# A change to a kernel

A Trainium2 kernel in raw Bass. Each change is traced through the code before it is run; then its result is given, and at the end why.

## The inputs

From the reference program:

~~~python
D_MODEL = 1024
BATCH = 1
SEQ = 512
DEPTH = 2
N_MEM = 256
RMS_EPS = 1e-6
N_SUBNORMS = 6
ML_HEADS = 4
ML_QK_DIM = D_MODEL // 2 // ML_HEADS
ML_V_DIM = D_MODEL // ML_HEADS
ML_CHUNK = 64
ML_GATE_CAP = 15.0
ML_IN_WIDTH = 2 * ML_HEADS * ML_QK_DIM + 2 * D_MODEL + 2 * ML_HEADS
SB_HEADS = 16
SB_HEAD_DIM = D_MODEL // SB_HEADS
SB_BLOCK = 128
XA_HEADS = 4
XA_HEAD_DIM = D_MODEL // XA_HEADS
D_FF = -(-8 * D_MODEL // (3 * 256)) * 256
N_ML_LAYERS = (DEPTH + 1) // 2
N_SB_LAYERS = DEPTH // 2
DEPTH_2 = 1
N_META = 16
HGRN_HEAD_V = 128
HGRN_WIDTH = D_MODEL // 2
HGRN_HEADS = HGRN_WIDTH // HGRN_HEAD_V
HGRN_EXPAND = 128
HGRN_KDIM = HGRN_HEADS * HGRN_EXPAND
CHUNK = 64
POOL_WINDOWS = (2, 4, 8, 16)
POOL_GROUPS = len(POOL_WINDOWS)
POOL_WIDTH = D_MODEL // 2
POOL_GROUP_DIM = POOL_WIDTH // POOL_GROUPS
D_FF_2 = 2816
CONV_WIDTH = 3
EPS = 1e-6
LOG_FLOOR = 1e-30
SPLITS = (HGRN_KDIM, HGRN_KDIM, HGRN_WIDTH, HGRN_WIDTH, POOL_WIDTH, D_MODEL, D_MODEL)
def setup_inputs(seed=0):
    out = dict(first_inputs(seed))
    for name, value in second_inputs(seed + 1).items():
        if name != "x":
            out[name + "_2"] = value
    return out
def setup_inputs(seed=0):
    import zlib
    import numpy as np
    out = dict(_drawn_inputs(seed))
    spreads = {}
    factors = {'ml_head_gain': 2.762,
     'meta_tokens_2': 2.862,
     'mix_norm_post_2': 3.044,
     'hgrn_out_norm_2': 5.481,
     'pool_scale_2': 4.024,
     'ffn_norm_post_2': 3.34,
     'ffn_conv_b_2': 8.0}
    for name, (base, spread) in spreads.items():
        noise = np.random.default_rng([zlib.crc32(name.encode()), seed]).standard_normal(out[name].shape)
        drawn = base * np.exp(spread * noise) if base else spread * noise
        out[name] = __import__('jax').numpy.asarray(drawn.astype(out[name].dtype))
    for name, factor in factors.items():
        out[name] = (out[name] * factor).astype(out[name].dtype)
    return out
~~~

## The kernel

This version passes the check below. Parts that the changes do not touch are left out, as marked.

~~~python
from contextlib import ExitStack
import numpy as np
import concourse.bass as bass
from concourse import mybir
from concourse.alu_op_type import AluOpType as ALU
F32 = mybir.dt.float32
F32R = mybir.dt.float32r
I32 = mybir.dt.int32
ACT = mybir.ActivationFunctionType
AX = mybir.AxisListType
P = 128
D = 1024
DT = D // P
S = 512
META = 16
N = S + META
# ... lines 17 to 23 left out
SB_H, SB_D = 16, 64
XA_H, XA_D = 4, 256
# ... lines 26 to 29 left out
RING = 4
# ... lines 31 to 50 left out
class Signal:
    def __init__(self, sem):
        self.sem, self.n = sem, 0
    def up(self, by=1):
        self.n += by
        return self.sem, by
    def now(self):
        return self.sem, self.n
    def at(self, n):
        return self.sem, n
# ... lines 61 to 63 left out
        self.at = -(-nc.sbuf_base // 64) * 64
    def place(self, name, shape, dt=F32, over=None):
        size = 4 * int(np.prod(shape[1:]))
        at = self.at if over is None else over
# ... lines 68 to 71 left out
CONST = {}
_at = 0
for _n, _w in (("ident", P), ("ones", P), ("neg_ones", P), ("neg_suffix", P), ("causal", P), ("strict", P),
               ("neg_fill", P), ("sel", ML_H * P), ("reset", N),
# ... lines 76 to 81 left out
def shape_constants():
# ... lines 83 to 85 left out
    put("ident", s == t)
    put("ones", 1.0)
    put("neg_ones", -1.0)
    put("neg_suffix", np.where(s >= t, -1.0, 0.0))
    put("causal", t >= s)
    put("strict", t > s)
    put("neg_fill", np.where(t > s, 0.0, -1e30))
# ... lines 93 to 96 left out
    for n, b in enumerate(LEVELS):
# ... lines 98 to 103 left out
ONE = [(META, N)]
TWO = [(0, HALF), (HALF, N)]
WIDE = [(0, S)]
MEM_PART = [(0, MEM)]
XS = slice(META, N)
G0 = META - 4
GW = N - G0
# ... lines 111 to 116 stand in the diff
    assert units.shape[0] == UNITS
    ctx = ExitStack()
    with ctx:
        pe, act, dve, pool, sp = nc.tensor, nc.scalar, nc.vector, nc.gpsimd, nc.sync
        m = Map(nc)
        sb = m.place
        sem = lambda name: Signal(ctx.enter_context(nc.semaphore(name)))
        x = sb("x", [P, DT, N])
        y_wide = m.at
        u_hi = sb("u_hi", [P, DT, N], F32R)
        u_lo = sb("u_lo", [P, DT, N], F32R)
# ... lines 128 to 151 left out
        ps = ctx.enter_context(nc.psum_tensor("ps", [P, 8, 512], F32))
        def area(at, *shape):
            size = int(np.prod(shape))
            assert at + size <= ARENA
            v = arena[:, at:at + size]
            if len(shape) == 2:
                return v.rearrange("p (a b) -> p a b", b=shape[1])
            if len(shape) == 3:
                return v.rearrange("p (a b c) -> p a b c", b=shape[1], c=shape[2])
            return v
        def halves(name, at, *shape):
            assert at + int(np.prod(shape)) <= ARENA
            v = sb(name, [P, *shape], F32R, over=arena_at + 4 * at)
            return v[(slice(None),) * (1 + len(shape))]
        tmp = area(tmp_at, 4, N)
        const = lambda name: consts[:, slice(*CONST[name])]
        ident, ones = const("ident"), const("ones")
# ... lines 169 to 174 left out
        ones_row = lambda n: const("ones")[0:n, 0:1].broadcast_to([n, S])
        flat = ps[:, :, :].rearrange("p b n -> p (b n)")
        ml_qT, ml_kT, ml_og = area(0, 4, S), area(2048, 4, S), area(8192, 8, S)
        ml_v = area(12288, 4, D)
        M_bc, floor_bc = area(16384, 4, S), area(18432, 4, S)
        gw, gb = area(20480, DT, 36), area(20480 + DT * 36, 4)
        sel_all = area(20480 + DT * 36 + 4, ML_H * P)
        gw_hi, gw_lo = (halves(f"gw{n}", 21504 + n * DT * 36, DT, 36) for n in range(2))
# ... lines 183 to 185 left out
        ml_w = area(4096, 2, SPAN)
        ml_h = area(22528, 4, S)
        den = [acc[:, 0:S], rstd_y[:, 0:S]]
        y_mix = area(0, 8, S)
        mem_in = area(4096, DT, MEM)
        m_hi, m_lo = halves("m_hi", 6144, DT, MEM), halves("m_lo", 8192, DT, MEM)
        rstd_m, m_sum, m_sq = tmp[:, 3, 0:MEM], tmp[:, 2, 0:MEM], tmp[:, 0:2, 0:MEM]
        xa_kT, xa_v, xa_qT = area(10240, DT, MEM), area(12288, 2, D), area(14336, 8, S)
        Pn, pT = area(3072, 8, MEM), area(5120, 4, S)
# ... lines 195 to 206 stand in the diff
        f, vp, q_hg, iT, g_hg = (proj[:, 4 * n:4 * n + 4, :] for n in range(5))
        flat_hn = lambda n: area(n * HN, HN)
        kT_hg, aT_hg, low_f = area(5 * HN, 4, N), area(6 * HN, 4, N), area(6 * HN, HN)
        work = 7 * HN
        masks = area(work, len(LEVELS), P).bitcast(I32)
        reset, inv = area(work + 896, N), area(work + 896 + N, 4, META)
        pool_w_sb = area(work + 1488, 4, P)
        bufs, _a = {}, work + 2000
        for name, size in (("e0", 1024), ("e1", 1024), ("a0", 1024), ("a1", 1024), ("sc", 1024), ("state", 512),
                           ("i_tok", 512), ("k_tok", 512), ("k_s", 1024)):
            bufs[name] = area(_a, size)
# ... lines 218 to 223 left out
        low = vecs[:, len(VEC) * DT + 4 * HALF_VEC["lower"]:len(VEC) * DT + 4 * HALF_VEC["lower"] + 4]
        sg = area(7 * HN, 16, N)
        y_mix2 = area(2 * DT * N, DT, N)
        landed = [sem(f"unit_landed{j}") for j in range(LAND)]
        unit_hi, unit_lo, unit_done = sem("unit_hi"), sem("unit_lo"), sem("unit_multiplied")
        x_loaded = [sem(f"x_loaded{n}") for n in range(DT // 2)]
        vecs_loaded, consts_loaded, gates_loaded, mem_loaded, mix_loaded, stored = (
            sem(n) for n in ("vecs_loaded", "consts_loaded", "gates_loaded", "mem_loaded", "mix_loaded", "out_stored"))
        full = [sem(f"bank{b}_full") for b in range(8)]
        emptied = [sem(f"bank{b}_emptied") for b in range(8)]
        act_own, dve_own, pool_own = sem("act_own"), sem("dve_own"), sem("pool_own")
        eps_set = sem("eps_set")
        x_new, u_hi_at, u_lo_at, x_sq, x_sum, rstd_at = (sem(n) for n in ("x_new", "u_hi", "u_lo", "x_squared", "x_summed", "rstd"))
        y_sum, rstd_y_at = sem("y_summed"), sem("rstd_y")
        mem_hi_at, mem_lo_at, mem_sq_at, mem_sum_at, rstd_m_at = (sem(n) for n in ("mem_hi", "mem_lo", "mem_squared", "mem_summed", "rstd_mem"))
        o_hi_at, o_lo_at = sem("mixed_hi"), sem("mixed_lo")
        ml_gate_v, ml_gate_s, ml_gw_hi, ml_gw_lo = (sem(n) for n in ("ml_gate_dve", "ml_gate_act", "ml_gw_hi", "ml_gw_lo"))
        ml_og_at, ml_arg, ml_exp, ml_s, ml_den, ml_h_at, ml_sq, ml_r, ml_gated, ml_scaled = (
# ... lines 242 to 249 stand in the diff
            sem(n) for n in ("hg_qk", "hg_i", "hg_k_copied", "hg_args", "hg_exp_k", "hg_exp_q", "hg_keys", "hg_queries", "hg_scores", "hg_i_tok",
                             "hg_k_tok", "hg_state", "hg_ends", "hg_o", "hg_o_squared", "hg_rstd", "hg_gated"))
        sg_at, z_at, b_hi_at, b_lo_at = (sem(n) for n in ("sg", "z", "branch_hi", "branch_lo"))
        holder = {}
        ready_at, emptied_at, emptied_by, banks_at = {}, {}, {}, {}
        def holds(name, banks, ready):
            s = emptied[banks[0]]
            s.n += 1
            ready_at[name], emptied_at[name], emptied_by[name], banks_at[name] = ready, (s.sem, s.n), (s.sem, 1), banks
            for b in banks:
                holder[b] = emptied_at[name]
        def u_rhs(k, c0, c1):
            return u_hi[:, k, c0:c1], u_lo[:, k, c0:c1]
# ... lines 263 to 268 left out
        def u_tok(k, b):
            cols = slice(META + b * P, META + (b + 1) * P)
            return u_hi[:, k, cols], u_lo[:, k, cols]
# ... lines 272 to 277 left out
        def tensor_engine():
# ... lines 279 to 283 left out
            def tile(u, q, k, rhs, parts, banks, first, last):
# ... lines 285 to 287 left out
                hi = w_hi[:, u % RING, q * P:(q + 1) * P]
                lo = w_lo[:, u % RING, q * P:(q + 1) * P]
                for h, (w, which) in enumerate(((hi, 0), (hi, 1), (lo, 0))):
# ... lines 291 to 358 left out
            def mlstm():
# ... lines 360 to 418 left out
                pe.wait_ge(*o_lo_at.at(8))
                outputs("ml_out", SQUARE, u_rhs, ONE, four)
            def attend_memory(l):
# ... lines 422 to 437 left out
                for i in range(2):
# ... lines 439 to 449 left out
                    for j in range(2):
                        h, B0 = 2 * i + j, 4 * j
                        pe.wait_ge(*xa_p.at(4 * l + h + 1))
                        for n in range(2):
                            await_empty([B0 + 2 + n])
                            for b in range(4):
                                ins = pe.transpose(ps[:, B0 + 2 + n, b * P:(b + 1) * P], Pn[:, 4 * j + b, n * P:(n + 1) * P], ident)
# ... lines 457 to 489 left out
            def stick_breaking():
                head(3, "sb_q", SQUARE, four, 3)
                outputs("sb_q", SQUARE, u_rhs, ONE, four, 3)
                outputs("sb_k", SQUARE, u_rhs, ONE, four)
                columns("sb", rstd[:, XS], 4, 7)
                by_token("sb_v", u_tok, 4)
                await_empty(range(8))
# ... lines 497 to 552 stand in the diff
                of_tile = lambda v, h, c: v[:, (h * nt + c) * T:(h * nt + c + 1) * T]
                levels = [B for B in LEVELS if B <= T]
                before = (0, 4, 11)[n_pass]
                if n_pass == 0:
                    await_empty(range(8))
                pe.wait_ge(*hg_qk.at(n_pass + 1))
                for c in range(nt):
# ... lines 560 to 577 left out
                for c in range(nt):
                    t = tiles_before + c
                    for bank, src, waits in ((4, o_hg, (hg_i.at(n_pass + 1), hg_it.at(t))), (5, ac[0], (hg_ke.at(2 * n_pass + 1), hg_kt.at(t)))):
                        for w_ in waits:
                            pe.wait_ge(*w_)
                        for h in range(HG_H):
                            ins = pe.transpose(ps[0:T, bank, h * P:(h + 1) * P], of_tile(src, h, c), ident)
# ... lines 585 to 605 left out
            def mix():
# ... lines 607 to 626 left out
                pe.wait_ge(*o_lo_at.at(24))
# ... lines 628 to 639 left out
        def scalar_engine():
            table = act.preload_act_table_set
            def hi_to(n):
                while unit_hi.n < min(n, UNITS):
# ... lines 644 to 647 left out
                    act.activation(w_hi[:, u % RING, :], w_land[:, u % LAND, :], ACT.Copy).then_inc(*unit_hi.up())
            def rsqrt_mean(name, parts, width, dst, raised):
                for b, (c0, c1) in enumerate(parts):
                    act.wait_ge(*ready_at[name, b])
                    act.activation(dst[:, c0:c1], ps[:, banks_at[name, b][0], 0:c1 - c0], ACT.Ln, bias=eps[:, 0:1],
                                   scale=1.0 / width).then_inc(*emptied_by[name, b])
# ... lines 654 to 656 left out
                act.activation(dst[:, a:z], dst[:, a:z], ACT.Exp, scale=-0.5).then_inc(*raised.up())
            def norm_step(n, k):
# ... lines 659 to 664 left out
                act.activation(u_hi[:, k, a:z], x[:, k, a:z], ACT.Copy, scale=col(gain, k)).then_inc(*u_hi_at.up())
# ... lines 666 to 690 left out
            def tokens(name, b, g, v_tok):
                act.wait_ge(*ready_at[name, g, b])
                act.activation(v_tok[:, b, g * 4 * P:(g + 1) * 4 * P], ps[:, 4 * g + b, :], ACT.Copy,
                               scale=rT[:, b:b + 1]).then_inc(*emptied_by[name, g, b])
            def mlstm():
# ... lines 696 to 749 left out
                for h in range(ML_H):
                    act.wait_ge(*ready_at["ml_bc", h, 1])
                    act.activation(floor_bc[:, h, :], ps[:, banks_at["ml_bc", h, 1][0], :], ACT.Copy).then_inc(*emptied_by["ml_bc", h, 1])
                for i in range(2):
                    for j in range(2):
                        h = 2 * i + j
                        act.wait_ge(*ml_arg.at(h + 1))
                        act.activation(ml_w[:, j, :], ml_w[:, j, :], ACT.Exp, scale=-1.0).then_inc(*ml_exp.up())
                    for j in range(2):
                        h, B0 = 2 * i + j, 3 * j
                        act.wait_ge(*ready_at["ml_den", h])
                        if i:
                            act.wait_ge(*o_lo_at.at(2 * h - 2))
                        act.activation(den[j], ps[:, B0, :], ACT.Abs).then_inc(*emptied_by["ml_den", h])
# ... lines 764 to 768 left out
                        act.activation(den[j], ps[:, 6 + j, :], ACT.Ln, bias=eps[:, 0:1], scale=1.0 / ML_DV).then_inc(*emptied_by["ml_ss", h])
                        act.wait_ge(*emptied_at["ml_ss", h])
                        act.activation(den[j], den[j], ACT.Exp, scale=-0.5).then_inc(*ml_r.up())
                    for n in range(4):
                        kk = 4 * i + n
                        act.wait_ge(*ml_scaled.at(kk + 1))
                        act.activation(u_hi[:, kk, XS], ml_h[:, n, :], ACT.Copy).then_inc(*o_hi_at.up())
                memory_load(0)
                y_out(0, "ml_out", SQUARE, y_mix, ONE, lambda o: memory_steps(0, o))
            def memory_load(l):
                act.wait_ge(*o_lo_at.at(8 * l + 8))
                act.dma_start(mem_in, memT.rearrange("(k p) n -> p k n", p=P)).then_inc(*mem_loaded.up(16))
            def memory_steps(l, o):
                if not 3 <= o < 7:
                    return
                for k in (2 * o - 6, 2 * o - 5):
                    if k == 0:
                        act.wait_ge(*mem_loaded.at(16 * (l + 1)))
                    act.activation(m_hi[:, k, :], mem_in[:, k, :], ACT.Copy, scale=col("mem", k)).then_inc(*mem_hi_at.up())
# ... lines 788 to 790 left out
            def attend_memory(l):
                n = 3 * l + 1
                scale = XA_D ** -0.5
# ... lines 794 to 812 left out
                for i in range(2):
                    for j in range(2):
# ... lines 815 to 818 left out
                        for b in range(4):
                            ins = act.activation(Pn[:, 4 * j + b, :], ps[:, B0 + b // 2, (b % 2) * MEM:(b % 2 + 1) * MEM], ACT.Exp,
                                                 bias=mx[:, 4 * j + b:4 * j + b + 1], scale=scale, accum_out=sm[:, 4 * j + b:4 * j + b + 1])
                        ins.then_inc(*emptied_by["xa_s", l, h])
                    for j in range(2):
# ... lines 824 to 827 left out
                        act.activation(pT[:, 2 * j + 1, :], ps[:, B0 + 3, :], ACT.Copy).then_inc(*emptied_by["xa_pT", l, h, 1])
                    for j in range(2):
                        h, B0 = 2 * i + j, 4 * j
                        for n_ in range(2):
                            act.wait_ge(*ready_at["xa_o", l, h, n_])
                            act.activation(u_hi[:, 2 * h + n_, XS], ps[:, B0 + n_, :], ACT.Copy).then_inc(*o_hi_at.up())
                y_out(3 * l + 1, f"xa_o{l}", SQUARE, y_mix, ONE)
                y_rstd(3 * l + 1, ONE)
            def ffn(i):
# ... lines 837 to 842 left out
                for o in range(2 * FT):
# ... lines 844 to 853 left out
                    else:
                        act.wait_ge(*hid_at.at(FT * i + f_ + 1))
                        act.activation(hid_hi[:, f_, :], tmp[:, 2 * (f_ % 2) + 1, 0:S], ACT.Copy).then_inc(*hid_hi_at.up())
                y_out(p, f"down{i}", DOWN, y_ffn, WIDE)
                y_rstd(p, ONE)
            def stick_breaking():
# ... lines 860 to 862 left out
                        hi_after(name, SQUARE, o)
                table("natural_log_exp_and_others")
                for j in range(8):
                    hi_to(UNIT["sb_v"] + j + LEAD + 1)
                    if j % 4 == 3:
                        if j == 3:
# ... lines 869 to 913 stand in the diff
                W, w = nt * T, HG_H * nt * T
                by_head = lambda v: v[:, 0:w].rearrange("p (h t) -> p h t", h=HG_H)
                levels = [B for B in LEVELS if B <= T]
                before, tiles_before = (0, 4, 11)[n_pass], (0, 1, 3)[n_pass]
                b_ = f[:, :, c0:c0 + W]
                if n_pass:
# ... lines 920 to 922 left out
                act.activation(by_head(o_hg), iT[:, :, c0:c0 + W], ACT.Copy).then_inc(*hg_i.up())
                for n, B in enumerate(levels):
                    e_, hb = ee[n % 2], B // 2
                    own = by_head(e_).rearrange("p h (n b) -> p h n b", b=B)
                    act.wait_ge(*hg_arg.at(before + n_pass + n + 1))
                    act.activation(own[:, :, :, 0:hb], own[:, :, :, 0:hb], ACT.Exp, scale=-1.0).then_inc(*hg_eA.up())
                    act.activation(own[:, :, :, hb:B], own[:, :, :, hb:B], ACT.Exp).then_inc(*hg_eB.up())
                last = b_.rearrange("p h (c t) -> p h c t", t=T)[:, :, :, T - 1:T]
                act.wait_ge(*hg_arg.at(before + n_pass + len(levels) + 1))
                act.activation(ee[0][:, 0:w], ee[0][:, 0:w], ACT.Exp).then_inc(*hg_eA.up())
                act.activation(decay_all[:, 0:HG_H * nt].rearrange("p (h c o) -> p h c o", h=HG_H, o=1), last, ACT.Exp)
                act.activation(by_head(ee[1]), b_, ACT.Exp).then_inc(*hg_eB.up())
                for c in range(nt):
                    t = tiles_before + c
                    for bank, dst, raised in ((4, i_tok, hg_it), (5, k_tok, hg_kt)):
# ... lines 938 to 940 left out
                        act.activation(dst[0:T, :], ps[0:T, bank, :], ACT.Copy).then_inc(*raised.up())
                act.wait_ge(*ready_at["hg_o", tiles_before + nt - 1])
                flat_o = o_hg[:, 0:w]
                if nt > 1:
                    act.activation(flat_o.rearrange("p (c m) -> p c m", c=nt), ps[:, 6:6 + nt, 0:HG_H * T], ACT.Copy).then_inc(*hg_o.up())
                else:
                    act.activation(flat_o, ps[:, 6, 0:w], ACT.Copy).then_inc(*hg_o.up())
                act.wait_ge(*hg_o.now())
                act.activation(ee[0][:, 0:w], flat_o, ACT.Square).then_inc(*hg_osq.up())
                for c in range(nt):
                    s0, s1 = c * HG_H * T, (c + 1) * HG_H * T
                    act.wait_ge(*ready_at["hg_ss", n_pass, c])
                    act.activation(ee[1][:, s0:s1], ps[:, 2 + c, 0:s1 - s0], ACT.Ln, bias=eps[:, 0:1], scale=1.0 / P).then_inc(*act_own.up())
                act.wait_ge(*act_own.now())
                act.activation(ee[1][:, 0:w], ee[1][:, 0:w], ACT.Exp, scale=-0.5).then_inc(*hg_r.up())
            def mix():
# ... lines 957 to 964 left out
                act.activation(gam, gam, ACT.Exp).then_inc(*mix_exp.up())
                hi_to(UNIT["mix_in"] + RING + 2)
                rsqrt_mean(("x", 6), TWO, D, rstd, rstd_at)
                for o in range(20):
                    hi_after("mix_in", PAIRS[:20], o)
                    if o == 4:
                        table("sigmoid_and_others")
                        act.wait_ge(*emptied_at["mix_in", 3])
                        act.activation(flat_hn(5), flat_hn(0), ACT.Sigmoid, scale=-1.0).then_inc(*mix_sig.up())
                        act.wait_ge(*mix_sig.now())
                        act.activation(flat_hn(0), flat_hn(0), ACT.Sigmoid).then_inc(*mix_sig.up())
                    if o == 8:
                        table("natural_log_exp_and_others")
                        act.wait_ge(*mix_clip.at(2))
                        act.activation(low_f, low_f, ACT.Ln).then_inc(*mix_log.up())
                        act.wait_ge(*mix_clip.at(3))
                        act.activation(flat_hn(0), flat_hn(0), ACT.Ln).then_inc(*mix_log.up())
# ... lines 982 to 993 left out
                for o in range(16):
# ... lines 995 to 997 left out
                    if o < 8:
                        act.activation(b_hi[:, o, :], aT_hg[:, o, :] if o < 4 else vp[:, o - 4, :], ACT.Copy).then_inc(*b_hi_at.up())
                for o in range(16):
                    hi_after("mix_branch", BRANCH, o)
                    if o % 2:
                        act.wait_ge(*z_at.at(o // 2 + 1))
                        act.activation(u_hi[:, o // 2, :], sq[:, 1, :], ACT.Copy).then_inc(*o_hi_at.up())
# ... lines 1005 to 1014 left out
        def vector_engine():
            def own():
                dve.wait_ge(*dve_own.now())
            def low_step(n, k):
# ... lines 1019 to 1021 left out
                dve.scalar_tensor_tensor(u_lo[:, k, a:z], x[:, k, a:z], col(gain, k), u_hi[:, k, a:z].bitcast(F32),
                                         ALU.mult, ALU.subtract).then_inc(*u_lo_at.up())
            def add(p, y, k, cols=XS):
                if k == 0:
                    dve.wait_ge(*rstd_y_at.at(p + 1))
                dve.scalar_tensor_tensor(y[:, k, :], y[:, k, :], col(POST[p], k), rstd_y[:, cols], ALU.mult, ALU.mult).then_inc(*dve_own.up())
                own()
                dve.tensor_tensor(x[:, k, cols], x[:, k, cols], y[:, k, :], ALU.add).then_inc(*x_new.up())
# ... lines 1030 to 1065 left out
            def mlstm():
# ... lines 1067 to 1126 left out
                for i in range(2):
# ... lines 1128 to 1169 left out
                    for n in range(4):
                        kk = 4 * i + n
                        dve.wait_ge(*o_hi_at.at(kk + 1))
                        dve.tensor_tensor(u_lo[:, kk, XS], ml_h[:, n, :], u_hi[:, kk, XS].bitcast(F32), ALU.subtract).then_inc(*o_lo_at.up())
                y_out(0, "ml_out", y_mix, META, S, lambda o: memory_steps(0, o))
            def memory_steps(l, o):
# ... lines 1176 to 1178 left out
                for k_ in [k - 1] * (k > 0) + [k] + [k + 1] * (k == DT - 2):
                    dve.wait_ge(*mem_hi_at.at(8 * l + k_ + 1))
                    dve.scalar_tensor_tensor(m_lo[:, k_, :], mem_in[:, k_, :], col("mem", k_), m_hi[:, k_, :].bitcast(F32),
                                             ALU.mult, ALU.subtract).then_inc(*mem_lo_at.up())
            def attend_memory(l):
                n, p = 3 * l + 1, 3 * l
                scale = XA_D ** -0.5
                def x_step(k):
# ... lines 1187 to 1191 left out
                    if k:
# ... lines 1193 to 1195 left out
                        dve.tensor_tensor(acc[:, XS], acc[:, XS], sq[:, k % 2, XS], ALU.add).then_inc(*x_sum.up())
# ... lines 1197 to 1212 left out
                for i in range(2):
                    for j in range(2):
# ... lines 1215 to 1219 left out
                        dve.tensor_reduce(m_, ps[:, B0:B0 + 2, :].rearrange("p c (b n) -> p (c b) n", n=MEM), AX.X, ALU.max).then_inc(*dve_own.up())
                        own()
                        dve.tensor_scalar(m_, m_, -scale, None, ALU.mult).then_inc(*xa_max.up())
                    for j in range(2):
# ... lines 1224 to 1226 left out
                        dve.reciprocal(s_, s_).then_inc(*dve_own.up())
# ... lines 1228 to 1233 left out
                    for j in range(2):
                        h, B0 = 2 * i + j, 4 * j
                        for n_ in range(2):
                            dve.wait_ge(*o_hi_at.at(8 + 16 * l + 2 * h + n_ + 1))
                            dve.tensor_tensor(u_lo[:, 2 * h + n_, XS], ps[:, B0 + n_, :], u_hi[:, 2 * h + n_, XS].bitcast(F32),
                                              ALU.subtract).then_inc(*emptied_by["xa_o", l, h, n_])
                y_out(3 * l + 1, f"xa_o{l}", y_mix, META, S)
            def ffn(i):
                n, p = (2, 5, 7)[i], (2, 5, 7)[i]
                prenorm(n, y_mix2 if i == 2 else y_mix, slice(0, N) if i == 2 else XS)
                rs, name = rstd[:, XS], f"up{i}"
                for o in range(2 * FT):
# ... lines 1246 to 1253 left out
                    elif o % 2 == 0:
                        gt = tmp[:, 2 * (f_ % 2), 0:GW]
                        for (c0, c1), b in zip(GATE_PARTS, banks_at[name, o]):
# ... lines 1257 to 1262 left out
                        dve.tensor_scalar(c, lag(0), tap(2), tap(3), ALU.mult, ALU.add).then_inc(*dve_own.up())
                        own()
                        dve.scalar_tensor_tensor(c, lag(1), tap(1), c, ALU.mult, ALU.add).then_inc(*dve_own.up())
                        own()
                        dve.scalar_tensor_tensor(c, lag(2), tap(0), c, ALU.mult, ALU.add).then_inc(*conv_at.up())
                    else:
# ... lines 1269 to 1273 left out
                        dve.tensor_tensor(hid_lo[:, f_, :], w, hid_hi[:, f_, :].bitcast(F32), ALU.subtract).then_inc(*hid_lo_at.up())
                y_out(p, f"down{i}", y_ffn, META, S)
            def stick_breaking():
                prenorm(3, y_ffn)
                for o in range(DT):
                    scaled("sb_q", o, sb_qT[:, o, :], ONE, SB_D ** -0.5)
                for o in range(DT):
                    scaled("sb_k", o, sb_kT[:, o, :], ONE)
                rstd_columns("sb", 4)
                for g in range(2):
# ... lines 1284 to 1311 stand in the diff
                by_head = lambda v: v[:, 0:w].rearrange("p (h t) -> p h t", h=HG_H)
                by_tile = lambda v: v[:, 0:w].rearrange("p (h c t) -> p h c t", h=HG_H, t=T)
                tile4 = lambda v: v.rearrange("p h (c t) -> p h c t", t=T)
                q_, k_, b_ = (v[:, :, c0:c0 + W] for v in (q_hg, kT_hg, f))
                sc3 = sc[0:T, 0:w].rearrange("p (g t) -> p g t", t=T)
                in_banks = lambda bank: ps[0:T, bank:bank + nt, 0:HG_H * T].rearrange("p c (h t) -> p (c h) t", t=T) if nt > 1 else                     ps[0:T, bank, 0:HG_H * T].rearrange("p (h t) -> p h t", t=T)
# ... lines 1318 to 1320 left out
                if n_pass == 0:
                    own()
# ... lines 1323 to 1331 left out
                def level_args(n):
# ... lines 1333 to 1338 left out
                    dve.tensor_tensor(blk(by_head(e_)), blk(b_), blk(b_)[:, :, :, hb - 1:hb].broadcast_to([P, HG_H, W // B, B]),
                                      ALU.subtract).then_inc(*hg_arg.up())
                level_args(0)
                for n, B in enumerate(levels):
# ... lines 1343 to 1356 left out
                    else:
                        dve.tensor_tensor(sc3, diagonal, bc(ident[0:T, 0:T]), ALU.mult).then_inc(*hg_sc.up())
# ... lines 1359 to 1362 left out
                dve.tensor_tensor(by_tile(ee[0]), last.broadcast_to([P, HG_H, nt, T]), tile4(b_), ALU.subtract).then_inc(*hg_arg.up())
# ... lines 1364 to 1368 left out
                for c in range(nt):
# ... lines 1370 to 1373 left out
                    for h in range(HG_H):
# ... lines 1375 to 1377 left out
                        else:
                            dve.scalar_tensor_tensor(state[:, hs], state[:, hs], decay_all[:, dc:dc + 1], ps[:, c, hs], ALU.mult, ALU.add).then_inc(*hg_st.up())
                flat_o = o_hg[:, 0:w]
                dve.wait_ge(*hg_r.at(n_pass + 1))
                dve.tensor_tensor(flat_o, flat_o, ee[1][:, 0:w], ALU.mult).then_inc(*dve_own.up())
# ... lines 1383 to 1387 left out
            def mix():
# ... lines 1389 to 1393 left out
                dve.tensor_tensor(gam, low, low, ALU.subtract).then_inc(*mix_gam.up())
                dve.wait_ge(*mix_exp.at(1))
                dve.reciprocal(lb, gam).then_inc(*dve_own.up())
                own()
                dve.tensor_tensor(gam, gam, lb, ALU.mult).then_inc(*dve_own.up())
                own()
                dve.tensor_tensor(lb, gam, gam, ALU.subtract).then_inc(*dve_own.up())
                own()
                dve.tensor_scalar(lb, lb, 0.0, 1.0, ALU.max, ALU.min).then_inc(*dve_own.up())
                own()
                dve.tensor_scalar(lb1, lb, -1.0, 1.0, ALU.mult, ALU.add).then_inc(*dve_own.up())
                own()
                dve.wait_ge(*rstd_at.at(7))
                def pool_sums(gi, width):
                    src, d, n = vp[:, gi, :], 1, 0
                    dve.wait_ge(*emptied_at["mix_in", 4 + gi])
                    while d < width:
# ... lines 1411 to 1413 left out
                        dve.tensor_tensor(dst[:, d:N], src[:, d:N], src[:, 0:N - d], ALU.add).then_inc(*dve_own.up())
                        src, d, n = dst, 2 * d, n + 1
                def pool_means(gi, width):
# ... lines 1417 to 1420 left out
                    dve.tensor_scalar(src[:, META:N], src[:, META:N], 1.0 / width, None, ALU.mult).then_inc(*dve_own.up())
                    own()
                    dve.tensor_tensor(src, src, vp[:, gi, :], ALU.subtract).then_inc(*mix_pool.up())
# ... lines 1424 to 1605 left out
def pack(*tile_lists):
    flat = [t for ts in tile_lists for t in ts]
    blank = np.zeros((P, P), np.float32)
    flat = [blank if t is None else t for t in flat]
# ... lines 1610 to 1651 left out
    full = [a["norm_gains"][l, n] for l in range(2) for n in range(6)]
# ... lines 1653 to 1668 left out
~~~

## The check

Each version is built for the chip and then run in the instruction-level simulator with its race detector on. The run must end, and the outputs must be finite and agree with the reference within bounds. A version can fail by a data race, a semaphore race, a deadlock, NaN or inf, wrong values, a read of memory that it has not written, or a refusal by the build. The simulator fills memory that was never written with NaN and refuses most reads of bytes that still belong to an earlier tile. The race detector takes semaphore waits and drains, with what follows from them, as order. Queue order serves between TensorE's matmuls and transposes, except in the row-tile case below; on another engine it does not order a compute instruction's write after an earlier compute instruction's read, whatever the distance. It also counts as data races, when nothing orders them, two engines on one PSUM bank and 32-partition quadrant, reads included; two matmuls from different row tiles of one tiling mode into one bank and quadrant; and two Pool instructions in which different Q7 cores both read or both write the same 16 partitions, the cores being counted from each operand's start partition. A wait on an engine's compute instruction covers its earlier compute instructions. Most reads of SBUF or PSUM bytes last written under another tensor's name are refused, padding included.

## Change 1, to the kernel above

~~~diff
--- before.py
+++ after.py
@@ -111,6 +111,9 @@
 GATE_PARTS = [(G0, G0 + GW // 2), (G0 + GW // 2, N)]
 AT = (0, 512, 1024, 896)
 SPAN = 1280
+SB_PS, SB_AT = (1024, 128, 512, 0), (768, 128, 512, 0)
+SB_PART = ((0, 768), (768, 1280))
+SB_PS_PART = ((0, 768), (1024, 1536))
 PRE = [("g00", ONE), ("g02", ONE), ("g04", ONE), ("g10", ONE), ("g12", ONE), ("g14", ONE), ("mix_pre", TWO), ("ffn_pre", TWO)]
 POST = ["g01", "g03", "g05", "g11", "g13", "g15", "mix_post", "ffn_post"]
 def build(nc, units, xT, memT, vecs_d, gates_w, gates_b, pool_w, conv_d, consts_d, masks_d, out):
@@ -195,12 +198,14 @@
         mx, sm = tmp[:, 0, 0:8], tmp[:, 1, 0:8]
         sb_qT, sb_kT = area(0, 8, S), area(4096, 8, S)
         sb_v = area(12288, 4, D)
-        sp_, aT_sb = area(16384, 2, SPAN), area(18944, 2, SPAN)
+        sp_ = area(16384, 2, SPAN)
+        aT_of = lambda h, i: area((18944, 10752)[i % 2] if h == 0 else 20224, SPAN)
         sp_hi, sp_lo = halves("sp_hi", 8192, 2, SPAN), halves("sp_lo", 21504, 2, SPAN)
+        sb_fill = halves("sb_fill", 24064, 3 * P)
         sums_c = sb("sums_c", [P, 4 * P], F32R, over=acc_at)
-        neg_ones, neg_suffix, ident_r, neg_fill = (sums_c[:, n * P:(n + 1) * P] for n in range(4))
-        scores = lambda h: flat[:, 3 * 512 * h:3 * 512 * h + SPAN]
-        block = lambda h, b, skip=0: flat[:, 3 * 512 * h + AT[b] + skip:3 * 512 * h + AT[b] + S - b * P]
+        neg_ones, neg_suffix, ident_r = (sums_c[:, n * P:(n + 1) * P] for n in range(3))
+        scores = lambda h, part: flat[:, 3 * 512 * h + SB_PS_PART[part][0]:3 * 512 * h + SB_PS_PART[part][1]]
+        block = lambda h, b, skip=0: flat[:, 3 * 512 * h + SB_PS[b] + skip:3 * 512 * h + SB_PS[b] + S - b * P]
         HN = HG_H * N
         b_hi, b_lo = halves("b_hi", 2 * HN, DT, N), halves("b_lo", 4 * HN, DT, N)
         proj = area(0, 20, N)
@@ -242,8 +247,8 @@
             sem(n) for n in ("ml_og", "ml_args", "ml_decays", "ml_weights", "ml_den", "ml_h", "ml_h_squared", "ml_h_rstd", "ml_h_gated", "ml_h_scaled"))
         xa_max, xa_exp, xa_p, xa_p0, xa_p1 = (sem(n) for n in ("xa_max", "xa_exp", "xa_weights", "xa_wT0", "xa_wT1"))
         hid_at, silu_at, hid_hi_at, hid_lo_at, conv_at = (sem(n) for n in ("hid", "gate_act", "hid_hi", "hid_lo", "gate_conv"))
-        sb_c, sb_ab, sb_sp, sb_hi_at, sb_lo_at, sb_a0, sb_a = (
-            sem(n) for n in ("sb_consts", "sb_log1p", "sb_softplus", "sb_hi", "sb_lo", "sb_weights0", "sb_weights"))
+        sb_c, sb_ab, sb_lo_at, sb_a0, sb_a = (
+            sem(n) for n in ("sb_consts", "sb_log1p", "sb_lo", "sb_weights0", "sb_weights"))
         mix_gam, mix_exp, mix_sig, mix_clip, mix_log, mix_pool, mix_g = (
             sem(n) for n in ("mix_bound", "mix_exp", "mix_sigmoid", "mix_clipped", "mix_logs", "mix_pooled", "mix_g"))
         hg_qk, hg_i, hg_ks, hg_arg, hg_eA, hg_eB, hg_k, hg_q, hg_sc, hg_it, hg_kt, hg_st, hg_ke, hg_o, hg_osq, hg_r, hg_end = (
@@ -497,56 +502,58 @@
                 pe.wait_ge(*sb_c.at(1))
                 def z(h, i):
                     R = slice(64 * h, 64 * h + 64)
-                    for b in range(4):
+                    if i:
+                        pe.wait_ge(*sb_a0.at(2 * (i - 1) + h + 1))
+                    for b in (3, 1, 2, 0):
                         if i and b == 0:
-                            pe.wait_ge(*sb_a0.at(2 * (i - 1) + h + 1))
-                        if i and b == 1:
                             pe.wait_ge(*sb_a.at(2 * (i - 1) + h + 1))
-                        ins = pe.matmul(block(h, b), sb_kT[R, i, b * P:(b + 1) * P], sb_qT[R, i, b * P:S],
-                                        start=b != 3, stop=False, skip_group_check=True)
+                        pe.matmul(block(h, b), sb_kT[R, i, b * P:(b + 1) * P], sb_qT[R, i, b * P:S],
+                                  start=b != 1, stop=False, skip_group_check=True)
+                        if b != 3:
+                            fill_ = sb_fill[:, 0:2 * P] if b == 1 else sb_fill[:, P:3 * P]
+                            at = 3 * 512 * h + SB_PS[3 if b == 1 else b]
+                            ins = pe.matmul(flat[:, at:at + 2 * P], ident_r, fill_, start=False, stop=False, skip_group_check=True)
                     ins.then_inc(*full[3 * h].up())
                     ready_at["sb_z", 2 * i + h] = full[3 * h].now()
                 def sums(h, i):
-                    pe.wait_ge(*sb_lo_at.at(2 * i + h + 1))
+                    at = 2 * i + h
+                    pe.wait_ge(*sb_lo_at.at(2 * at + 1))
+                    for b in (3, 2, 1, 0):
+                        for j in range(3, b, -1):
+                            for part in (sp_hi, sp_lo):
+                                pe.matmul(block(h, b, (j - b) * P), neg_ones, part[:, h, SB_AT[j]:SB_AT[j] + S - j * P],
+                                          start=False, stop=False, skip_group_check=True)
+                        if b == 0:
+                            pe.wait_ge(*sb_lo_at.at(2 * at + 2))
+                        for part in (sp_hi, sp_lo):
+                            ins = pe.matmul(block(h, b), neg_suffix, part[:, h, SB_AT[b]:SB_AT[b] + S - b * P],
+                                            start=False, stop=part is sp_lo, skip_group_check=True)
+                        if b < 2:
+                            ins.then_inc(*full[3 * h + 1].up())
+                            ready_at["sb_sums", at, 1 - b] = full[3 * h + 1].now()
+                def times_v(i):
+                    pe.wait_ge(*sb_a.at(2 * i + 2))
+                    if i >= 2:
+                        pe.wait_ge(*o_lo_at.at(8 + i - 1))
                     for b in range(4):
-                        for part in (sp_hi, sp_lo):
-                            for j in range(3, b, -1):
-                                pe.matmul(block(h, b, (j - b) * P), neg_ones, part[:, h, AT[j]:AT[j] + S - j * P],
-                                          start=False, stop=False, skip_group_check=True)
-                            pe.matmul(block(h, b), neg_suffix, part[:, h, AT[b]:AT[b] + S - b * P],
-                                      start=False, stop=False, skip_group_check=True)
-                        ins = pe.matmul(block(h, b)[:, 0:P], ident_r, neg_fill, start=False, stop=True, skip_group_check=True)
-                    ins.then_inc(*full[3 * h + 1].up())
-                    ready_at["sb_sums", 2 * i + h] = full[3 * h + 1].now()
-                def times_v(h, i, blocks):
-                    if 0 in blocks:
-                        pe.wait_ge(*sb_a.at(2 * i + h + 1))
-                        if i and h == 0:
-                            pe.wait_ge(*o_lo_at.at(8 + i))
-                    for b in blocks:
-                        ins = pe.matmul(ps[64 * h:64 * h + 64, 6, b * P:S], sb_v[:, b, i * P + 64 * h:i * P + 64 * h + 64],
-                                        aT_sb[:, h, AT[b]:AT[b] + S - b * P], start=b == 0, stop=b == 3, skip_group_check=True)
-                    if 3 in blocks:
-                        ins.then_inc(*full[6].up())
-                        ready_at["sb_av", 2 * i + h] = full[6].now()
+                        for h in range(2):
+                            ins = pe.matmul(ps[64 * h:64 * h + 64, 6 + i % 2, b * P:S], sb_v[:, b, i * P + 64 * h:i * P + 64 * h + 64],
+                                            aT_of(h, i)[:, SB_AT[b]:SB_AT[b] + S - b * P], start=b == 0, stop=b == 3, skip_group_check=True)
+                    ins.then_inc(*full[6 + i % 2].up())
+                    ready_at["sb_av", i] = full[6 + i % 2].now()
                 z(0, 0)
                 z(1, 0)
-                sums(0, 0)
                 for i in range(SB_H // 2):
                     more = i + 1 < SB_H // 2
+                    sums(0, i)
                     if more:
                         z(0, i + 1)
-                        times_v(0, i, (0, 1))
-                        sums(1, i)
-                        times_v(0, i, (2, 3))
+                    if i:
+                        times_v(i - 1)
+                    sums(1, i)
+                    if more:
                         z(1, i + 1)
-                        times_v(1, i, (0, 1))
-                        sums(0, i + 1)
-                        times_v(1, i, (2, 3))
-                    else:
-                        sums(1, i)
-                        times_v(0, i, (0, 1, 2, 3))
-                        times_v(1, i, (0, 1, 2, 3))
+                times_v(SB_H // 2 - 1)
                 pe.wait_ge(*o_lo_at.at(16))
                 outputs("sb_out", SQUARE, u_rhs, ONE, four)
             def hgrn(n_pass, nt, T, first):
@@ -869,45 +876,53 @@
                             act.wait_ge(*emptied_at["sb", "columns"])
                         for b in (1, 3):
                             tokens("sb_v", b, j // 4, sb_v)
-                for n, name in enumerate(("neg_ones", "neg_suffix", "ident", "neg_fill")):
-                    ins = act.activation(sums_c[:, n * P:(n + 1) * P], const(name), ACT.Copy)
+                for n, name in enumerate(("neg_ones", "neg_suffix", "ident")):
+                    act.activation(sums_c[:, n * P:(n + 1) * P], const(name), ACT.Copy)
+                for n in range(3):
+                    ins = act.activation(sb_fill[:, n * P:(n + 1) * P], const("neg_fill" if n < 2 else "ident"), ACT.Copy, scale=1.0 if n < 2 else 0.0)
                 ins.then_inc(*sb_c.up())
-                def softplus(h, i):
-                    v, at = sp_[:, h, :], 2 * i + h
-                    act.wait_ge(*ready_at["sb_z", at])
+                def abs_exp(h, i):
+                    act.wait_ge(*ready_at["sb_z", 2 * i + h])
                     if i:
-                        act.wait_ge(*ready_at["sb_sums", at - 2])
-                    act.activation(v, scores(h), ACT.Abs).then_inc(*act_own.up())
+                        act.wait_ge(*ready_at["sb_sums", 2 * i + h - 2, 1])
+                    for n, (a, z_) in enumerate(SB_PART):
+                        act.activation(sp_[:, h, a:z_], scores(h, n), ACT.Abs).then_inc(*act_own.up())
+                    for n, (a, z_) in enumerate(SB_PART):
+                        v = sp_[:, h, a:z_]
+                        act.wait_ge(*act_own.at(act_own.n - 1))
+                        act.activation(v, v, ACT.Exp, scale=-1.0).then_inc(*act_own.up())
+                def log1p(h, i):
                     act.wait_ge(*act_own.now())
-                    act.activation(v, v, ACT.Exp, scale=-1.0).then_inc(*act_own.up())
-                    act.wait_ge(*act_own.now())
-                    act.activation(v, v, ACT.Ln, bias=1.0).then_inc(*sb_ab.up())
-                def upper(h, i):
-                    act.wait_ge(*sb_sp.at(2 * i + h + 1))
-                    act.activation(sp_hi[:, h, :], sp_[:, h, :], ACT.Copy).then_inc(*sb_hi_at.up())
+                    for a, z_ in SB_PART:
+                        v = sp_[:, h, a:z_]
+                        act.activation(v, v, ACT.Ln, bias=1.0).then_inc(*sb_ab.up())
                 def weights(h, i):
                     at = 2 * i + h
-                    act.wait_ge(*ready_at["sb_sums", at])
-                    if i:
-                        act.wait_ge(*ready_at["sb_av", at - 2])
-                    act.activation(aT_sb[:, h, 0:512], scores(h)[:, 0:512], ACT.Exp).then_inc(*sb_a0.up())
-                    act.activation(aT_sb[:, h, 512:SPAN], scores(h)[:, 512:SPAN], ACT.Exp).then_inc(*sb_a.up())
-                for h in range(2):
-                    softplus(h, 0)
-                    upper(h, 0)
-                weights(0, 0)
+                    old = i - 2 if h == 0 else i - 1
+                    if old >= 0:
+                        act.wait_ge(*ready_at["sb_av", old])
+                    for n, ((a, z_), raised) in enumerate(zip(SB_PART, (sb_a0, sb_a))):
+                        act.wait_ge(*ready_at["sb_sums", at, n])
+                        act.activation(aT_of(h, i)[:, a:z_], scores(h, n), ACT.Exp).then_inc(*raised.up())
+                def out_hi(i):
+                    act.wait_ge(*ready_at["sb_av", i])
+                    act.activation(u_hi[:, i, XS], ps[:, 6 + i % 2, :], ACT.Copy).then_inc(*o_hi_at.up())
+                abs_exp(0, 0)
+                log1p(0, 0)
+                abs_exp(1, 0)
                 for i in range(SB_H // 2):
                     more = i + 1 < SB_H // 2
+                    weights(0, i)
+                    log1p(1, i)
                     if more:
-                        softplus(0, i + 1)
+                        abs_exp(0, i + 1)
+                        log1p(0, i + 1)
                     weights(1, i)
                     if more:
-                        upper(0, i + 1)
-                        softplus(1, i + 1)
-                        weights(0, i + 1)
-                        upper(1, i + 1)
-                    act.wait_ge(*ready_at["sb_av", 2 * i + 1])
-                    act.activation(u_hi[:, i, XS], ps[:, 6, :], ACT.Copy).then_inc(*o_hi_at.up())
+                        abs_exp(1, i + 1)
+                    if i:
+                        out_hi(i - 1)
+                out_hi(SB_H // 2 - 1)
                 memory_load(1)
                 y_out(3, "sb_out", SQUARE, y_mix, ONE, lambda o: memory_steps(1, o))
             def hgrn(n_pass, nt, T, c0):
@@ -1284,28 +1299,25 @@
                     for b in (0, 2):
                         tokens("sb_v", b, g, sb_v)
                 def softplus(h, i):
-                    v = sp_[:, h, :]
-                    dve.wait_ge(*sb_ab.at(2 * i + h + 1))
-                    dve.scalar_tensor_tensor(v, scores(h), 0.0, v, ALU.max, ALU.add).then_inc(*dve_own.up())
-                    own()
-                    for b in range(4):
-                        d = v[:, AT[b]:AT[b] + P]
-                        ins = dve.tensor_tensor(d, d, const("strict"), ALU.mult)
-                    ins.then_inc(*sb_sp.up())
-                def lower(h, i):
-                    dve.wait_ge(*sb_hi_at.at(2 * i + h + 1))
-                    dve.tensor_tensor(sp_lo[:, h, :], sp_[:, h, :], sp_hi[:, h, :].bitcast(F32), ALU.subtract).then_inc(*sb_lo_at.up())
-                for h in range(2):
-                    softplus(h, 0)
-                    lower(h, 0)
+                    for n, (a, z_) in enumerate(SB_PART):
+                        v, hi, lo = (t[:, h, a:z_] for t in (sp_, sp_hi, sp_lo))
+                        dve.wait_ge(*sb_ab.at(2 * (2 * i + h) + n + 1))
+                        dve.scalar_tensor_tensor(v, scores(h, n), 0.0, v, ALU.max, ALU.add).then_inc(*dve_own.up())
+                        own()
+                        dve.tensor_copy(hi, v).then_inc(*dve_own.up())
+                        own()
+                        dve.tensor_tensor(lo, v, hi.bitcast(F32), ALU.subtract).then_inc(*sb_lo_at.up())
+                def out_lo(i):
+                    dve.wait_ge(*o_hi_at.at(16 + i + 1))
+                    dve.tensor_tensor(u_lo[:, i, XS], ps[:, 6 + i % 2, :], u_hi[:, i, XS].bitcast(F32), ALU.subtract).then_inc(*o_lo_at.up())
+                softplus(0, 0)
                 for i in range(SB_H // 2):
+                    softplus(1, i)
                     if i + 1 < SB_H // 2:
                         softplus(0, i + 1)
-                        lower(0, i + 1)
-                        softplus(1, i + 1)
-                        lower(1, i + 1)
-                    dve.wait_ge(*o_hi_at.at(16 + i + 1))
-                    dve.tensor_tensor(u_lo[:, i, XS], ps[:, 6, :], u_hi[:, i, XS].bitcast(F32), ALU.subtract).then_inc(*o_lo_at.up())
+                    if i:
+                        out_lo(i - 1)
+                out_lo(SB_H // 2 - 1)
                 y_out(3, "sb_out", y_mix, META, S, lambda o: memory_steps(1, o))
             def hgrn(n_pass, nt, T, c0, first):
                 W, w = nt * T, HG_H * nt * T
~~~

### Trace

1. The hunks, in order.
- Constants: `SB_PS` (PSUM offsets 1024, 128, 512, 0), `SB_AT` (SBUF offsets 768, 128, 512, 0), two parts for each.
- Buffers: `aT_of` gives head 0 arena 18944 or 10752 by parity of i and head 1 arena 20224. New `sb_fill` at 24064, 384 wide. `scores` takes a part.
- Semaphores: `sb_sp` and `sb_hi_at` go.
- TensorE: `z` is reordered and adds fill matmuls, `sums` signals twice, `times_v` alternates banks 6 and 7.
- ScalarE: writes `sb_fill`; `abs_exp`, `log1p`, `weights`, `out_hi`.
- VectorE: `softplus` now writes `sp_hi` and `sp_lo`; `out_lo`.

2. PSUM layout. For head 0, block 3 is [0,128) and block 1 is [128,512), both in bank 0. Block 2 is [512,768) in bank 1 and block 0 is [1024,1536) in bank 2. Head 1 takes banks 3 to 5. Part 0 is the first two banks of a head, part 1 the third. Every output stays within one bank. The SBUF parts [0,768) and [768,1280) match `SB_AT`.

3. Start flags. The order is `(3, 1, 2, 0)` with `start=b != 1`. Block 3 clears bank 0's bits, and block 1 overwrites cleared columns; the Trainium skill, "PSUM — Partial Sum Buffer", gives this idiom for disjoint columns. The fill after b=1 covers [0,256) with two `neg_fill` copies, the diagonals of blocks 3 and 1. For b=2 and b=0, `sb_fill[:, P:3 * P]` is `neg_fill` followed by zeros. All these columns have their bits set, so they add.

4. Values. A masked score is -1e30. Abs gives 1e30, Exp gives 0, Ln(1) gives 0, and `max(score, 0)` gives 0. Softplus is therefore 0 where `strict` used to zero it, and the final Exp gives 0. Nothing overflows.

5. `sums` counts. For `at`, it waits on `sb_lo_at` 2·at+1; VectorE raises twice per head in the order (0,0), (1,0), (0,1), which is `at` order. Before the second wait, the matmuls read only blocks j ≥ 1, in SBUF part 0. Do they write PSUM part 1 too early? For b == 0 the loop `for j in range(3, b, -1)` runs first and writes `block(h, 0, (j - b) * P)`, which is bank 2 (bank 5 for head 1). Only after those six matmuls comes `pe.wait_ge(*sb_lo_at.at(2 * at + 2))`.

6. Who reads bank 2 then? VectorE `softplus(0, 0)` at n=1 issues `scalar_tensor_tensor(v, scores(h, n), 0.0, v, ...)` on [1024,1536), after `sb_ab.at(2)`. TensorE has waited only for `sb_lo_at` = 1, raised by the n=0 subtract, which is earlier on the VectorE queue than this read. No wait places the read before the six `neg_ones` matmuls. The reverse order is absent too: `sb_ab` = 2 follows from `ready_at["sb_z", 0]`, raised before `sums`. A TensorE write and a VectorE read of columns 128 to 511 of bank 2, all quadrants, are unordered on the first trip. The same holds at every `at` up to 15, where the waits are 31 and 32. This is a data race whatever the timing, and a late read would also see altered scores.

7. ScalarE readers of that bank. Both Abs reads precede `log1p`, whose `sb_ab` raise covers them and reaches TensorE through `sb_lo_at`. `weights` n=0 waits on the raise at b=1 and reads banks 0 and 1 while TensorE writes bank 2; the banks differ. n=1 waits on the b=0 raise. Closed.

8. `z` rewrites. `z(0, 1)` waits on `sb_a0` 1 before banks 0 and 1, and `sb_a` 1 before bank 2. `weights` runs in `at` order, so `z(1, 7)` waits on 14, raised by `weights(1, 6)`. VectorE's reads are covered by `sb_lo_at` 2·at+2, waited earlier on TensorE. Row tiles: `z(0)` uses rows 0 to 63 and `z(1)` rows 64 to 127, in separate banks. The fill is a full 128-row matmul, another tiling mode, so the check's same-mode rule is not met.

9. In-place ScalarE chain. After two Abs, `act_own.n - 1` names the first Abs; after the first Exp raises, `n - 1` names the second Abs. `log1p(1, i)` waits on `act_own.now()`, the last Exp of `abs_exp(1, i)`. `abs_exp` overwrites `sp_` after `ready_at["sb_sums", at - 2, 1]`, which follows VectorE's last read through `sb_lo_at`. VectorE's rewrite of `sp_hi` and `sp_lo` follows the same wait through `sb_ab`.

10. `aT` buffers. `weights(0, 2)` reuses 18944 after `sb_av` 0, and `weights(1, 1)` reuses 20224 after `sb_av` 0. `times_v(i)` waits on `sb_a` 2i+2, covering both heads. Range [10752,12032) lies above `sp_hi` (ends at 10752) and below `sb_v` (12288). It overlaps `xa_kT`, whose layer-0 readers end before this phase; ScalarE writes it before any read here. `sb_fill` ends at 24448; `ARENA` is left out, so the assert cannot be tested. It overlaps `ml_h`, which is finished, and is written under its own name before `sb_c`.

11. Output banks. `times_v(2)` rewrites bank 6 after `o_lo_at` 9, raised by `out_lo(0)`; the base 8 agrees with the final `at(16)`. `out_lo(i)` waits on `o_hi_at` 17+i, so ScalarE and VectorE do not meet on the bank. The heads write partitions 0 to 63 and 64 to 127, so each start clears only its own quadrants. Bank 7's earlier user is covered by `await_empty(range(8))`.

12. Deadlock. TensorE at i=1: `z(0, 2)` needs `weights(0, 1)`, which has old = -1. `times_v(0)` needs `weights(1, 0)`, already issued. `weights(1, 1)` needs `times_v(0)` and `sums(1, 1)`; the latter needs `softplus(1, 1)`, which sits behind no `out_lo` at that point. At i=2, `weights(0, 2)` needs `times_v(0)`, done at i=1. At i=3, `times_v(2)` needs `out_lo(0)`, which needs `out_hi(0)` at the end of ScalarE's i=1. `softplus(1, 2)` behind it is then free. No cycle appears. At build, the `ready_at` keys are all set while TensorE is traced.

13. New operand. `dve.tensor_copy(hi, v)` writes float32r from float32 in SBUF, a 4-byte to 4-byte copy on equal partitions, with `own()` on either side. On whether the build accepts this pairing on VectorE, the Trainium skill does not say; printed lines such as the `u_lo` subtract already write float32r from that engine.

14. Weighing. Counts, flags and values hold. The open build points (`ARENA`, the float32r copy) are only possible faults. The fault of step 6 is certain on every schedule and is met in `sums(0, 0)`: the b == 0 `neg_ones` matmuls write bank 2 before the wait that covers VectorE's read of it. The forecast is a data race.

Verdict before the run: it fails with a data race (chance of passing: 4 in 100).

### Result

The version failed with a data race.

~~~text
PsumBankConflict: PSUM bank conflict (core 0): PE WRITE(ps) and the earlier DVE READ(ps) both use PSUM bank 2, partitions 0-31, and nothing orders them: the earlier instruction is DVE instruction #415 and engine PE is only synchronized with DVE instructions through #414.
Prior Instruction I-16544 : DVE TensorScalarPtr wait:S[sb_log1p]>=2 out=[dt.float32@arena_68_set+17152:[[24640, 128], [1, 512]]] in=[dt.float32@ps_set+1024:[[4096, 128], [1, 512]], 0, dt.float32@arena_68_set+17152:[[24640, 128], [1, 512]]] op0=AluOpType.max reverse0=False op1=AluOpType.add reverse1=False apply_transpose=False is_tensor_scalar_addr=False is_scalar_tensor_tensor=True is_tensor_tensor_scan=False negate_second_output=False  update:S[dve_own]++1
Current Instruction I-4341 :  PE Matmult out=[dt.float32@ps_set+1408:[[4096, 128], [1, 128]]] in=[dt.float32r@sp_hi_75_set:[[2560, 128], [1, 128]], dt.float32r@sums_c_78_set:[[512, 128], [1, 128]]] start_tensor_calc=False stop_tensor_calc=False tile_size=(128, 128) tile_position=(0, 0) 
~~~

## Trying a fix

Step 6 found this fault. DVE instruction #415 is the `softplus` read at `ps` offset 1024, gated by `sb_log1p` 2. The PE write at 1408 is `block(h, 0, 3 * P)` in bank 2, while PE knows DVE only through #414. The `2 * at + 2` wait must precede the b == 0 `neg_ones` matmuls.

~~~diff
--- before.py
+++ after.py
@@ -520,10 +520,10 @@
                     pe.wait_ge(*sb_lo_at.at(2 * at + 1))
                     for b in (3, 2, 1, 0):
+                        if b == 0:
+                            pe.wait_ge(*sb_lo_at.at(2 * at + 2))
                         for j in range(3, b, -1):
                             for part in (sp_hi, sp_lo):
                                 pe.matmul(block(h, b, (j - b) * P), neg_ones, part[:, h, SB_AT[j]:SB_AT[j] + S - j * P],
                                           start=False, stop=False, skip_group_check=True)
-                        if b == 0:
-                            pe.wait_ge(*sb_lo_at.at(2 * at + 2))
                         for part in (sp_hi, sp_lo):
                             ins = pe.matmul(block(h, b), neg_suffix, part[:, h, SB_AT[b]:SB_AT[b] + S - b * P],
~~~

`sb_lo_at` 2·at + 2 is raised after VectorE's part 1 read, so every write to bank 2 or 5 in `sums` now follows it. The count is unchanged and TensorE already made this wait; VectorE needs none of the six matmuls to reach it, so no new cycle arises. Part 0 still signals at b == 1. The remaining risk is a hidden fault in the `sb_fill` or `aT_of` placement, or in left-out lines. Chance of passing: 85 in 100.

The patched version passed the check.

The run confirms that, with the wait ahead of the b == 0 `neg_ones` matmuls, the whole version passes; it was not run on a chip. The patch cures the fault. It gives up the overlap of those six matmuls with VectorE's part 1 work, and they now also wait for the copy and the subtract, not just for the read. A wait there for a raise on the part 1 `scalar_tensor_tensor`, with the `2 * at + 2` wait left before the b == 0 `neg_suffix` matmuls, would hold the six back only for the read; the `neg_suffix` matmuls still need the copy and the subtract.

## Why change 1 failed

The rule comes from the check and from the Trainium skill, "PSUM — Partial Sum Buffer": two engines on one bank and quadrant need an order between them. Before the change, one VectorE read covered all of a head's scores, and `sb_lo_at` was raised only after it, so the single wait in `sums` covered every bank that the matmuls wrote.

On a chip the outcome would depend on timing (not run). That page says overlapping accesses raise a collision error and mostly give the reader wrong data, and a late read would see scores with sums already added.

The trace in hindsight. Steps 5 and 6 decided it and hold: they name the bank, the read and the six `neg_ones` matmuls. Step 10 says that the assert cannot be tested, and step 14 carried that on as an open point. It could be tested: `ml_h = area(22528, 4, S)` ends at 24576 and meets the same bound in the passing kernel, so 24448 is within `ARENA`. Steps 10, 11 and 12 rested in part on left-out lines: the end of the `xa_kT` and `ml_h` users, the body of `await_empty`, and the order in which `ready_at` is filled. The failing version got past the build, so the float32r `tensor_copy` left open in step 13 is accepted. The patched version moves only TensorE's second wait in `sums`, and its pass bears out the rest of the change in the simulator; on a chip it was not run.

To carry over. When one wait is split into per-part waits, check every matmul issued before the later wait for the PSUM bank it writes, not only the SBUF part it reads. Each other engine's access to that bank in the same quadrants must be ordered before or after the matmul; a read that needs the values from before it must be covered by what the matmul's engine has already waited for.
